# A change to a kernel

A Trainium2 kernel in Tile. Each change is traced through the code before it is run; then its result is given, and at the end why.

## The inputs

From the reference program:

~~~python
D_MODEL = 1024
BATCH = 1
SEQ = 1024
DEPTH = 2
A_HEADS = 4
A_DK = 64
A_DV = 128
B_HEADS = 4
B_DK = 128
B_DV = 128
B_CONV = 5
C_WIDTH = 512
C_CONV = 31
D_HEADS = 8
D_DH = 64
D_GROUPS = ((128, 1), (512, 4), (2048, 16))
REL_BUCKETS = 32
REL_MAX_DIST = 1024
CHUNK = 64
EPS = 1e-6
NEG = -1e30
MIX_EVEN = A_HEADS * A_DV + B_HEADS * B_DV
MIX_ODD = C_WIDTH + D_HEADS * D_DH
B_QKV = B_HEADS * (2 * B_DK + B_DV)
EVEN_SPLITS = (A_HEADS * A_DK, A_HEADS * A_DK, A_HEADS * A_DV, A_HEADS * A_DV, 4 * A_HEADS, B_QKV, 4 * B_HEADS, MIX_EVEN)
ODD_SPLITS = (C_WIDTH, C_WIDTH, D_HEADS * D_DH, D_HEADS * D_DH, D_HEADS * D_DH, MIX_ODD)
EVEN_IN = sum(EVEN_SPLITS)
ODD_IN = sum(ODD_SPLITS)
N_EVEN = (DEPTH + 1) // 2
N_ODD = DEPTH // 2
kernel_name = 'bidir_hybrid_mlstm_gdn_conformer_dilated'
_drawn_inputs = setup_inputs
def setup_inputs(seed: int = 0) -> dict:
    key = jax.random.key(seed)
    ks = jax.random.split(key, 24)
    f32 = jnp.float32
    def nrm(k, shape, sd):
        return jax.random.normal(k, shape, f32) * sd
    forget_b = jnp.linspace(3.0, 6.0, A_HEADS, dtype=f32)
    m_gate_b = jnp.concatenate([nrm(ks[6], (N_EVEN, 2, A_HEADS), 0.1), forget_b + nrm(ks[7], (N_EVEN, 2, A_HEADS), 0.1)], axis=1)
    dt = jnp.exp(jax.random.uniform(ks[8], (N_EVEN, 2, B_HEADS), f32, math.log(1e-3), math.log(1e-1)))
    dt_bias = dt + jnp.log(-jnp.expm1(-dt))
    a_log = jnp.log(jax.random.uniform(ks[9], (N_EVEN, 2, B_HEADS), f32, 1.0, 16.0))
    return {
        'x': nrm(ks[0], (BATCH, SEQ, D_MODEL), 1.0),
        'c': nrm(ks[1], (BATCH, D_MODEL), 1.0),
        'norm_g': 1.0 + nrm(ks[2], (DEPTH, D_MODEL), 0.02),
        'ada_w': nrm(ks[3], (DEPTH, D_MODEL, 3 * D_MODEL), D_MODEL ** -0.5),
        'ada_b': nrm(ks[4], (DEPTH, 3 * D_MODEL), 0.02),
        'ev_w_in': nrm(ks[5], (N_EVEN, D_MODEL, EVEN_IN), D_MODEL ** -0.5),
        'ev_m_gate_b': m_gate_b,
        'ev_dn_dt_bias': dt_bias,
        'ev_dn_a_log': a_log,
        'ev_dn_conv_w': nrm(ks[10], (N_EVEN, B_CONV, B_QKV), B_CONV ** -0.5),
        'ev_m_norm_g': 1.0 + nrm(ks[11], (N_EVEN, A_HEADS * A_DV), 0.02),
        'ev_dn_norm_g': 1.0 + nrm(ks[12], (N_EVEN, B_HEADS * B_DV), 0.02),
        'ev_w_out': nrm(ks[13], (N_EVEN, MIX_EVEN, D_MODEL), MIX_EVEN ** -0.5),
        'od_w_in': nrm(ks[14], (N_ODD, D_MODEL, ODD_IN), D_MODEL ** -0.5),
        'od_dw_w': nrm(ks[15], (N_ODD, C_CONV, C_WIDTH), C_CONV ** -0.5),
        'od_dw_b': nrm(ks[16], (N_ODD, C_WIDTH), 0.02),
        'od_ln_g': 1.0 + nrm(ks[17], (N_ODD, C_WIDTH), 0.02),
        'od_ln_b': nrm(ks[18], (N_ODD, C_WIDTH), 0.02),
        'od_w_out': nrm(ks[19], (N_ODD, MIX_ODD, D_MODEL), MIX_ODD ** -0.5),
        'rel_bias': nrm(ks[20], (REL_BUCKETS, D_HEADS), 0.5),
        'final_g': 1.0 + nrm(ks[21], (D_MODEL,), 0.02),
    }
def setup_inputs(seed=0):
    import zlib
    import numpy as np
    out = dict(_drawn_inputs(seed))
    spreads = {}
    factors = {'norm_g': 3.313,
     'ev_m_norm_g': 8.0,
     'ev_dn_norm_g': 8.0,
     'od_dw_b': 8.0,
     'od_ln_g': 8.0,
     'od_ln_b': 8.0,
     'final_g': 2.746}
    for name, (base, spread) in spreads.items():
        noise = np.random.default_rng([zlib.crc32(name.encode()), seed]).standard_normal(out[name].shape)
        drawn = base * np.exp(spread * noise) if base else spread * noise
        out[name] = jnp.asarray(drawn.astype(out[name].dtype))
    for name, factor in factors.items():
        out[name] = (out[name] * factor).astype(out[name].dtype)
    return out
~~~

## The kernel

This version passes the check below. Parts that the changes do not touch are left out, as marked.

~~~python
from contextlib import ExitStack
import numpy as np
import concourse.bass as bass
import concourse.tile as tile
from concourse import mybir
from concourse.masks import make_identity
from concourse._compat import with_exitstack
F32 = mybir.dt.float32
F32R = mybir.dt.float32r
AF = mybir.ActivationFunctionType
ALU = mybir.AluOpType
AX = mybir.AxisListType
PSUM = bass.MemoryType.PSUM
DRAM = bass.MemoryType.DRAM
P = 128
T = 1024
D = 1024
KT = 8
NCH = 8
EPS = 1e-6
NEG = -1e30
N1 = 383
N23 = 511
def t5_bucket(rel):
    n = np.abs(rel)
    large = 8 + (np.log(np.maximum(n, 1).astype(np.float32) / np.float32(8)) / np.float32(np.log(128.0)) * np.float32(8)).astype(np.int32)
    large = np.minimum(large, 15)
    return (rel > 0).astype(np.int32) * 16 + np.where(n < 8, n, large)
# ... lines 29 to 43 left out
def trunk(ctx, tc, x, c, norm_g, ada_w, ada_b, ev_w_in, ev_m_gate_b, ev_dn_dt_bias, ev_dn_a_log,
# ... lines 45 to 48 left out
    def pool(name, bufs, space=None):
        kw = {"space": space} if space is not None else {}
        return ctx.enter_context(tc.tile_pool(name=name, bufs=bufs, **kw))
    cst = pool("cst", 1)
    pg = pool("pg", 1)
    wk = pool("wk", 2)
# ... lines 55 to 57 left out
    psw = psw_s.enter_context(tc.tile_pool(name="psw", bufs=6, space=PSUM))
    def right(name, bufs):
        st = ExitStack()
        return st, st.enter_context(tc.tile_pool(name=name, bufs=bufs, side="right"))
    PAGES = {"h": 16, "a": 8, "k": 4, "b": 3}
    def page(name, shape=(P, T), dt=F32, tag="b"):
        return pg.tile(list(shape), dt, tag=tag, name=name, bufs=PAGES[tag])
    BANKS = {"t": 1, "A": 2, "B": 2, "C": 1}
    banks = {}
    def bank(name, shape=(P, 512), tag="t"):
        if not banks:
            return psw.tile(list(shape), F32, tag="w", name=name)
        return banks["pool"].tile(list(shape), F32, tag=tag, name=name, bufs=BANKS[tag])
    def ibank(name, shape=(P, 512)):
        return psi.tile(list(shape), F32, tag="in", name=name)
    def f(ap):
        return ap.bitcast(F32)
    def low():
        return tc.high_priority(-100000)
    def behind(ins, first):
        tc.add_manual_dep(ins, first.name, mybir.DependencyInfo(mybir.DependencyClass.NoSync, mybir.DependencyReason.DATA),
                          reason="issue order")
    pace = {"gen": None, "n": 0}
    TICKS = 7
    uid = [0]
    def nm(s):
        uid[0] += 1
        return f"{s}_{uid[0]}"
    def htile(name):
        return wk.tile([P, 512], F32, tag="h", name=nm(name), bufs=3)
    def half(hf):
        return slice(hf * 512, hf * 512 + 512)
    def mm(o, l, r, s, e):
        return nc.tensor.matmul(o, lhsT=l, rhs=r, start=s, stop=e).ins
    ident = cst.tile([P, P], F32, name="ident")
    make_identity(nc, ident)
    one = cst.tile([P, P], F32, name="one")
    nc.vector.memset(one, 1.0)
    expo = cst.tile([P, 2, 32], F32, name="expo")
    nc.vector.memset(expo[:, 0, :], -0.5)
    nc.vector.memset(expo[:, 1, :], 0.5)
    def powh(dst, src, n, pos=False):
        nc.gpsimd.tensor_tensor(out=dst, in0=src, in1=expo[:, 1 if pos else 0, 0:n], op=ALU.pow)
    def tr(o, i):
        k = i.shape[0]
        nc.tensor.transpose(o, i, ident[:k, :k])
    right_s, pst = right("pst", 1)
    vst = pst.tile([P, P], F32, name="vst")
    nc.vector.memset(vst, 0.0)
    def rows(r0, ap, n):
        nc.sync.dma_start(out=vst[r0:r0 + n, :], in_=ap)
# ... lines 109 to 112 left out
    def load_x(ti):
        xt = page(nm("x"), tag="a")
        nc.sync.dma_start(out=xt, in_=x[0, ti * P:(ti + 1) * P, :])
        xts.append(xt)
    def load_ada(l, c0):
        r = []
        for k2 in range(4):
            t_ = pst.tile([P, 2, 512], F32, tag="ada", name=nm("ada"), bufs=6)
            nc.sync.dma_start(out=t_, in_=ada_w[l, k2 * 256:k2 * 256 + 256, c0:c0 + 512].rearrange("(k p) c -> p k c", p=P))
            r.append(t_)
        return r
# ... lines 124 to 128 left out
    vec = cst.tile([P, P], F32, name="vec")
    b_ = bank("vecps")
    tr(b_[:, 0:P], vst)
    nc.vector.tensor_copy(out=vec, in_=b_[:, 0:P])
    C_C, C_NG, C_MG, C_DG, C_DWB, C_LG, C_LB, C_AB = 0, 8, 24, 28, 32, 36, 40, 44
    cs = cst.tile([P, 8], F32, name="cs")
# ... lines 135 to 137 left out
    modc = [cst.tile([P, 16], F32, name=f"modc{l}") for l in range(2)]
    gs = [cst.tile([P, 8], F32, name=f"gs{l}") for l in range(2)]
    def ada_sum(tiles, name):
        acc = htile(name)
        for k in range(KT):
            w_ = tiles[k // 2][:, k % 2, :]
            if k == 0:
                nc.vector.tensor_scalar(out=acc, in0=w_, scalar1=cs[:, 0:1], scalar2=None, op0=ALU.mult)
            else:
                nc.vector.scalar_tensor_tensor(out=acc, in0=w_, scalar=cs[:, k:k + 1], in1=acc, op0=ALU.mult, op1=ALU.add)
        return acc
    def ada_cols(l, acc, b0):
        ps = bank(nm("adaps"))
        for b in range(4):
            mm(ps[:, b:b + 1], acc[:, b * P:(b + 1) * P], one[:, 0:1], True, True)
        nc.vector.tensor_tensor(out=modc[l][:, b0:b0 + 4], in0=ps[:, 0:4], in1=vec[:, C_AB + 24 * l + b0:C_AB + 24 * l + b0 + 4], op=ALU.add)
    def fold(l, k0, n):
        nc.vector.scalar_tensor_tensor(out=gs[l][:, k0:k0 + n], in0=modc[l][:, 8 + k0:8 + k0 + n], scalar=1.0,
                                       in1=vec[:, C_NG + 8 * l + k0:C_NG + 8 * l + k0 + n], op0=ALU.add, op1=ALU.mult)
    def token_rms(xt, junk):
        ss = wk.tile([P, 1], F32, tag="ss", name=nm("ss"), bufs=4)
        r = wk.tile([P, 1], F32, tag="rr", name=nm("rr"), bufs=4)
        nc.scalar.activation(out=junk, in_=xt, func=AF.Square, scale=1.0 / 32.0, accum_out=ss)
        nc.vector.tensor_scalar(out=ss, in0=ss, scalar1=EPS, scalar2=None, op0=ALU.add)
        powh(r, ss, 1)
        return r
    def to_hT(l, xns, ks, hT):
        hhi, hlo = hT
        for k in ks:
            ps = bank(nm("hps"), tag="B")
            for i, xn in enumerate(xns):
                tr(ps[:, i * P:(i + 1) * P], xn[:, k * P:(k + 1) * P])
            h = htile("h")
            nc.scalar.activation(out=h, in_=ps, func=AF.Identity, scale=gs[l][:, k:k + 1], bias=modc[l][:, k:k + 1])
            nc.vector.tensor_copy(out=hhi[k], in_=h)
            nc.vector.tensor_tensor(out=hlo[k], in0=h, in1=f(hhi[k]), op=ALU.subtract)
    def alloc_hT(l, tags=("h", "h")):
        r = []
        for w, tag in zip(("hi", "lo"), tags):
            t = [page(nm(f"h{w}{l}"), (P, 2, 512), F32R, tag) for _ in range(4)]
            r.append([t[k // 2][:, k % 2, :] for k in range(KT)])
        return r
    def wsplit(w_ap, name):
        raw = wk.tile([P, KT, P], F32, tag="wraw", name=nm("wraw"))
        hi = wk.tile([P, KT, P], F32R, tag="whi", name=nm("whi"))
        lo = wk.tile([P, KT, P], F32R, tag="wlo", name=nm("wlo"))
        ld = nc.sync.dma_start(out=raw, in_=w_ap.rearrange("(k p) c -> p k c", p=P))
        if pace["gen"] is not None:
            pace["load"] = ld.ins
            pace["n"] += 1
            for i in range(TICKS):
                next(pace["gen"], None)
        nc.scalar.copy(out=hi, in_=raw)
        nc.gpsimd.tensor_tensor(out=lo, in0=raw, in1=f(hi), op=ALU.subtract)
        return hi, lo
    def prod(ps, w, hT_h, ks):
        (hi, lo), (hhi, hlo) = w, hT_h
        for k in ks:
            mm(ps, hi[:, k, :], hhi[k], k == 0, False)
            mm(ps, hi[:, k, :], hlo[k], False, False)
            pace["mm"] = mm(ps, lo[:, k, :], hhi[k], False, k == KT - 1)
    def project(w, hT, name, use):
        for hf in range(2):
            ps = ibank(nm(name))
            prod(ps, w, hT[hf], range(KT))
            use(hf, ps)
    w0 = ev_w_in[0]
    def in0(c0, name, use):
        project(wsplit(w0[:, c0:c0 + P], name), hT, name, use)
    for ti in range(4):
        load_x(ti)
    ada = {}
    for c0 in (0, 1024):
        ada[c0] = load_ada(0, c0)
    wgr = pst.tile([P, KT, 32], F32, name="wgr")
    nc.sync.dma_start(out=wgr[:, :, 0:16], in_=w0[:, 1536:1552].rearrange("(k p) c -> p k c", p=P))
    nc.sync.dma_start(out=wgr[:, :, 16:32], in_=w0[:, 3088:3104].rearrange("(k p) c -> p k c", p=P))
    for ti in range(4, 8):
        load_x(ti)
    junk0 = page("junk0", tag="k")
    for ti in range(8):
# ... lines 219 to 229 left out
    nc.scalar.copy(out=wghi, in_=zg)
    nc.gpsimd.tensor_tensor(out=wglo, in0=zg, in1=f(wghi), op=ALU.subtract)
    group = [(wghi, wglo)] + [wsplit(w0[:, 2064 + h * P:2064 + h * P + P], "dk") for h in range(2)]
    hT = [alloc_hT(0) for _ in range(2)]
    gps = []
    for hf in range(2):
        to_hT(0, xts[hf * 4:hf * 4 + 4], range(4), hT[hf])
        gps.append([ibank(nm("first")) if hf == 0 and i < 2 else bank(nm("first")) for i in range(len(group))])
        for w_, ps in zip(group, gps[hf]):
            prod(ps, w_, hT[hf], range(4))
    for c0 in (512, 1536):
# ... lines 241 to 244 left out
    for hf in range(2):
        to_hT(0, xts[hf * 4:hf * 4 + 4], range(4, 8), hT[hf])
        for w_, ps in zip(group, gps[hf]):
            prod(ps, w_, hT[hf], range(4, 8))
    cwst = pst.tile([P, P], F32, name="cwst")
    nc.vector.memset(cwst, 0.0)
    nc.sync.dma_start(out=cwst[0:60, :], in_=ev_dn_conv_w[0].rearrange("j (r p) -> (j r) p", p=P))
    cw = cst.tile([P, 60], F32, name="cw")
    b_ = bank("cwps")
    tr(b_[:, 0:P], cwst)
    nc.vector.tensor_copy(out=cw, in_=b_[:, 0:60])
    gv = cst.tile([P, 6], F32, name="gv")
# ... lines 257 to 268 left out
    SELF, SELR = gv[:, 3:4], gv[:, 4:5]
    kT = [page(f"kT{h}", tag="k") for h in range(4)]
    kt_d = dr.tile([T, 4, P], F32, name="kt_d")
    vt_d = dr.tile([T, 4, P], F32, name="vt_d")
    ssk = cst.tile([P, NCH, 4], F32, name="ssk")
    ssq = cst.tile([P, NCH, 4], F32, name="ssq")
    ivr = cst.tile([P, NCH, 4], F32, name="ivr")
    def conv_in():
        xp = page(nm("xp"), (P, T + 4))
        nc.gpsimd.memset(xp[:, 0:2], 0.0)
        nc.gpsimd.memset(xp[:, T + 2:T + 4], 0.0)
        return xp, lambda hf, ps: nc.scalar.copy(out=xp[:, 2 + hf * 512:514 + hf * 512], in_=ps)
    def conv5(xp, cidx, y):
        w_ = lambda j: cw[:, j * 12 + cidx:j * 12 + cidx + 1]
        nc.vector.tensor_scalar(out=y, in0=xp[:, 0:T], scalar1=w_(0), scalar2=None, op0=ALU.mult)
        for j in range(1, 5):
            nc.vector.scalar_tensor_tensor(out=y, in0=xp[:, j:j + T], scalar=w_(j), in1=y, op0=ALU.mult, op1=ALU.add)
        nc.scalar.activation(out=xp[:, 0:T], in_=y, func=AF.Tanh, scale=0.5)
        nc.vector.scalar_tensor_tensor(out=y, in0=xp[:, 0:T], scalar=1.0, in1=y, op0=ALU.add, op1=ALU.mult)
    def squares(b_, ss, q, h):
        junk = wk.tile([P, P], F32, tag="junk", name=nm("junk"))
        for i in range(4):
            nc.scalar.activation(out=junk, in_=b_[:, i * P:(i + 1) * P], func=AF.Square,
                                 accum_out=ss[:, q * 4 + i, h:h + 1])
    def turn(src, q):
        b_ = bank(nm("turn"))
        for i in range(4):
            tr(b_[:, i * P:(i + 1) * P], src[:, (q * 4 + i) * P:(q * 4 + i + 1) * P])
        return b_
    def put_t(dst, t_, q, h):
        nc.sync.dma_start(out=dst[q * 512:q * 512 + 512, h, :].rearrange("(c p) d -> p c d", p=P),
                          in_=t_.rearrange("p (c d) -> p c d", d=P))
    def dn_k(h, xp):
        conv5(xp, 4 + h, kT[h])
        for q in range(2):
            b_ = turn(kT[h], q)
            squares(b_, ssk, q, h)
            t_ = htile("kt")
            nc.scalar.copy(out=t_, in_=b_)
            put_t(kt_d, t_, q, h)
    right_s.close()
    right_a, pa = right("pa", 1)
    g_row = dr.tile([2, D], F32, name="g_row")
    def modulation():
        for l, c0 in ((0, 2048), (0, 2560), (1, 0), (1, 1024), (1, 512), (1, 1536), (1, 2048), (1, 2560)):
            acc = pa.tile([P, 512], F32, tag="macc", name=nm("macc"), bufs=2)
            for k in range(KT):
                t_ = pa.tile([P, 512], F32, tag="ada", name=nm("ada"), bufs=2)
# ... lines 317 to 338 left out
    def rtile(name):
        return pr.tile([P, T], F32, name=name)
    Pg = rtile("Pg")
    for hf in range(2):
# ... lines 343 to 345 left out
        xp, use = conv_in()
        for hf in range(2):
# ... lines 348 to 354 left out
        xp, use = conv_in()
# ... lines 356 to 365 left out
    def set_reset(n, plain, at):
        for r_, pos in zip(rst, (0, P - 1)):
            nc.gpsimd.memset(r_[0:n], plain)
            nc.gpsimd.memset(ch3(r_)[0:n, :, pos:pos + 1], at)
# ... lines 370 to 373 left out
    def choose(dst, a, b, n):
        nc.vector.tensor_scalar(out=dst, in0=a, scalar1=SELF[0:n], scalar2=None, op0=ALU.mult)
        nc.vector.scalar_tensor_tensor(out=dst, in0=b, scalar=SELR[0:n], in1=dst, op0=ALU.mult, op1=ALU.add)
    def both(dst, src, op0, op1, n):
        nc.vector.tensor_tensor_scan(out=cF[0:n], data0=rst[0][0:n], data1=src, initial=0.0, op0=op0, op1=op1)
        nc.vector.tensor_tensor_scan(out=cB[0:n, ::-1], data0=rst[1][0:n, ::-1], data1=src[:, ::-1], initial=0.0, op0=op0, op1=op1)
        choose(dst, cF[0:n], cB[0:n], n)
    both(cs1, La, ALU.mult, ALU.add, P)
    tot = cst.tile([P, NCH], F32, name="tot")
# ... lines 383 to 387 left out
    bl = cst.tile([8, NCH], F32, name="bl")
# ... lines 389 to 393 left out
    amax = cst.tile([8, NCH], F32, name="amax")
    nc.vector.tensor_reduce(out=amax, in_=ch3(cs1)[0:8], axis=AX.X, op=ALU.max)
    MF = cst.tile([8, NCH + 1], F32, name="MF")
    MB = cst.tile([8, NCH + 1], F32, name="MB")
# ... lines 398 to 401 left out
    mprev = cst.tile([8, NCH], F32, name="mprev")
    choose(mprev, MF[:, 0:8], MB[:, 1:9], 8)
    muend = cst.tile([8, NCH], F32, name="muend")
    nc.vector.tensor_tensor(out=muend, in0=mprev, in1=amax, op=ALU.max)
    wold = cst.tile([8, NCH], F32, name="wold")
    nc.vector.tensor_tensor(out=wold, in0=mprev, in1=muend, op=ALU.subtract)
    nc.scalar.activation(out=wold, in_=wold, func=AF.Exp)
    def bc8(t_, r0=0):
        return t_[r0:r0 + 8, :].rearrange("p (c o) -> p c o", o=1).to_broadcast([8, NCH, P])
# ... lines 411 to 420 left out
    nmu_d = dr.tile([8, T], F32, name="nmu_d")
    wrow_d = dr.tile([8, T], F32, name="wrow_d")
    gc_d = dr.tile([8, T], F32, name="gc_d")
    wold_d = dr.tile([8, NCH], F32, name="wold_d")
    gl_d = dr.tile([8, NCH], F32, name="gl_d")
# ... lines 426 to 430 left out
    woldb = cst.tile([P, 2, 2, NCH], F32, name="woldb")
# ... lines 432 to 434 left out
    eglb = cst.tile([P, 8, NCH], F32, name="eglb")
    nc.sync.dma_start(out=eglb, in_=gl_d.rearrange("(o r) c -> o r c", o=1).to_broadcast([P, 8, NCH]))
    nc.scalar.activation(out=eglb, in_=eglb, func=AF.Exp)
    col1 = cst.tile([P, NCH, 32], F32, name="col1")
    col2 = cst.tile([P, NCH, 32], F32, name="col2")
# ... lines 440 to 445 left out
    kwf = cst.tile([P, NCH, 8], F32, name="kwf")
    nc.scalar.activation(out=kwf, in_=col2[:, :, 8:16], func=AF.Exp)
    flo = cst.tile([P, NCH, 8], F32, name="flo")
    nc.vector.tensor_tensor(out=flo, in0=col1[:, :, 8:16], in1=col2[:, :, 0:8], op=ALU.add)
    nc.scalar.activation(out=flo, in_=flo, func=AF.Exp, scale=-1.0)
    ngc = cst.tile([P, NCH, 8], F32, name="ngc")
    nc.vector.tensor_scalar(out=ngc, in0=col1[:, :, 24:32], scalar1=-1.0, scalar2=None, op0=ALU.mult)
    negE = cst.tile([P, NCH, 8], F32, name="negE")
    nc.scalar.activation(out=negE, in_=col1[:, :, 24:32], func=AF.Exp)
    nc.vector.tensor_scalar(out=negE, in0=negE, scalar1=-1.0, scalar2=None, op0=ALU.mult)
    kef = cst.tile([P, NCH, 8], F32, name="kef")
    nc.scalar.activation(out=kef, in_=col2[:, :, 24:32], func=AF.Exp)
    right_r.close()
    def sel_mask(ap, d):
        cm_, pat = (-1, 1) if d == 0 else (1, -1)
        nc.gpsimd.affine_select(out=ap, in_=ap, pattern=[[0, 4], [pat, P]], compare_op=ALU.is_ge, fill=NEG, base=0,
                                channel_multiplier=cm_)
    def brow(src, d, ch):
        return src[4 * d:4 * d + 4, ch * P:(ch + 1) * P].rearrange("(o h) l -> o h l", o=1).to_broadcast([P, 4, P])
    cc = cst.tile([P, NCH, 8], F32, name="cc")
    ncc = cst.tile([P, NCH, 8], F32, name="ncc")
    def dn_scales():
        nc.vector.tensor_scalar(out=ssk, in0=ssk, scalar1=4.0 * EPS, scalar2=None, op0=ALU.add)
        fl = lambda t_: t_.rearrange("p a b -> p (a b)")
        powh(fl(ivr), fl(ssk), 32, pos=True)
        nc.vector.tensor_scalar(out=ivr, in0=ivr, scalar1=0.5, scalar2=None, op0=ALU.mult)
        rec = cst.tile([P, NCH, 4], F32, name="rec")
        nc.vector.reciprocal(out=rec, in_=ssk)
        for d in range(2):
            nc.vector.tensor_tensor(out=cc[:, :, 4 * d:4 * d + 4], in0=bcol[:, :, 4 * d:4 * d + 4], in1=rec, op=ALU.mult)
        nc.vector.tensor_scalar(out=ncc, in0=cc, scalar1=-1.0, scalar2=None, op0=ALU.mult)
    def decays(B_, d, ch):
        sel_mask(B_, d)
        for h in range(4):
            nc.scalar.activation(out=B_[:, h, :], in_=B_[:, h, :], func=AF.Exp, bias=ngc[:, ch, 4 * d + h:4 * d + h + 1])
    nd_d = dr.tile([2, NCH, 4, P, P], F32, name="nd_d")
    xi_d = dr.tile([2, 2, NCH, 4, 64, 64], F32, name="xi_d")
    xt_d = dr.tile([2, 2, NCH, 4, 64, 64], F32, name="xt_d")
    def etile(tag):
        return wk.tile([P, 4, P], F32, tag=tag, name=nm("E"), bufs=2)
    def dn_system(ch):
        tcs = slice(ch * P, ch * P + P)
        KK = bank(nm("KK"), (P, 4, P), "B")
        for h in range(4):
            mm(KK[:, h, :], kT[h][:, tcs], kT[h][:, tcs], True, True)
        B_ = pn.tile([P, 8, P], F32, tag="N", name=nm("N"), bufs=4)
# ... lines 492 to 499 left out
    def dn_inverse(NL, pb):
        iv = lambda shape: pb.tile(shape, F32, tag="iv", name=nm("iv"), bufs=1)
# ... lines 502 to 530 left out
    qT_d = dr.tile([4, P, T], F32, name="qT_d")
    def dn_q(h):
        xp, use = conv_in()
        in0(1552 + h * P, "dq", use)
        y = page(nm("qT"))
        conv5(xp, h, y)
        nc.sync.dma_start(out=qT_d[h], in_=y)
        for q in range(2):
            squares(turn(y, q), ssq, q, h)
    def dn_v(h):
        xp, use = conv_in()
        in0(2576 + h * P, "dv", use)
        y = page(nm("vT"))
        conv5(xp, 8 + h, y)
        for q in range(2):
            b_ = turn(y, q)
            t_ = htile("vt")
            nc.vector.tensor_tensor(out=t_.rearrange("p (c d) -> p c d", d=P), in0=b_.rearrange("p (c d) -> p c d", d=P),
                                    in1=ivr[:, q * 4:q * 4 + 4, h:h + 1].to_broadcast([P, 4, P]), op=ALU.mult)
            put_t(vt_d, t_, q, h)
    gcol = cst.tile([P, 8], F32, name="gcol")
    nc.vector.tensor_scalar(out=gcol[:, 0:4], in0=vec[:, C_MG:C_MG + 4], scalar1=0.25, scalar2=None, op0=ALU.mult)
    nc.vector.tensor_scalar(out=gcol[:, 4:8], in0=vec[:, C_DG:C_DG + 4], scalar1=0.5, scalar2=None, op0=ALU.mult)
    mix_d = dr.tile([8, P, T], F32, name="mix_d")
    def gate_chunk(cidx):
        g_ = page(nm("zt"))
        def use_z(hf, ps):
            gh = g_[:, half(hf)]
            nc.scalar.activation(out=gh, in_=ps, func=AF.Tanh, scale=0.5)
            nc.vector.scalar_tensor_tensor(out=gh, in0=gh, scalar=1.0, in1=ps, op0=ALU.add, op1=ALU.mult)
            nc.scalar.mul(out=gh, in_=gh, mul=gcol[:, cidx:cidx + 1])
# ... lines 562 to 564 left out
            def use_mo(hf, ps):
                gh, uh = g_[:, half(hf)], u_[:, half(hf)]
                nc.scalar.activation(out=uh, in_=ps, func=AF.Tanh, scale=0.5)
                nc.vector.scalar_tensor_tensor(out=gh, in0=uh, scalar=1.0, in1=gh, op0=ALU.add, op1=ALU.mult)
# ... lines 569 to 577 left out
    NL = pb.tile([P, 64, 64], F32, name="NL")
# ... lines 579 to 595 left out
    oml_d = dr.tile([NCH, P, 4, P], F32, name="oml_d")
    mC = [None, None]
    seen1 = set()
    def mlstm_step(j):
        for d in range(2):
            ch = j if d == 0 else NCH - 1 - j
            tcs = slice(ch * P, ch * P + P)
            E = etile("Em")
# ... lines 604 to 614 left out
            if j > 0:
                qt = pm.tile([P, 2, P], F32, tag="qt", name=nm("qt"), bufs=1)
# ... lines 617 to 621 left out
            den = wk.tile([P, 2, 2], F32, tag="den", name=nm("den"))
# ... lines 623 to 648 left out
            if j < NCH - 1:
                kw = pm.tile([P, 4, 64], F32, tag="kw", name=nm("kw"), bufs=1)
# ... lines 651 to 659 left out
                if j == 0:
                    mC[d] = pm.tile([P, 2, P + 1], F32, tag=f"mC{d}", name=nm("mC"), bufs=1)
# ... lines 662 to 673 left out
    for cidx in range(4):
# ... lines 675 to 694 left out
    def dn_step(j):
        for d in range(2):
# ... lines 697 to 700 left out
            Y = pc.tile([P, 4, P], F32, tag="Y", name=nm("Y"))
# ... lines 702 to 705 left out
            aux = pc.tile([P, 2, 4, 64], F32, tag="aux", name=nm("aux"), bufs=3)
# ... lines 707 to 716 left out
            B_ = etile(("E", "Em")[d])
            nc.sync.dma_start(out=B_, in_=brow(gc_d, d, ch))
            if j > 0:
                qe = pc.tile([P, 4, P], F32, tag="qe", name=nm("qe"))
# ... lines 721 to 728 left out
            vv = pc.tile([P, 4, P], F32, tag="vv", name=nm("vv"))
# ... lines 730 to 747 left out
            if j < NCH - 1:
                ke = pc.tile([P, 4, P], F32, tag="ke", name=nm("ke"))
# ... lines 750 to 755 left out
                if j == 0:
                    Sst[d] = pc.tile([P, 4, P], F32, tag=f"S{d}", name=nm("S"), bufs=1)
# ... lines 758 to 770 left out
    def load_wout(w, gate, tags="h" * 16):
        his, los = [], []
        for k in range(KT):
            raw = wk.tile([P, D], F32, tag="wraw", name=nm("woraw"))
            nc.sync.dma_start(out=raw, in_=w[k * P:(k + 1) * P, :])
            nc.vector.tensor_tensor(out=raw, in0=raw, in1=gate, op=ALU.mult)
            hi = page(nm("wohi"), dt=F32R, tag=tags[2 * k])
            lo = page(nm("wolo"), dt=F32R, tag=tags[2 * k + 1])
            nc.scalar.copy(out=hi, in_=raw)
            (nc.gpsimd, nc.vector)[k % 2].tensor_tensor(out=lo, in0=raw, in1=f(hi), op=ALU.subtract)
            his.append(hi)
            los.append(lo)
        return his, los
    def out_tile(m, wo, use):
        his, los = wo
        hi = wk.tile([P, KT, P], F32R, tag="whi", name=nm("mhi"))
        lo = wk.tile([P, KT, P], F32R, tag="wlo", name=nm("mlo"))
        nc.scalar.copy(out=hi, in_=m)
        nc.vector.tensor_tensor(out=lo, in0=m, in1=f(hi), op=ALU.subtract)
        for hf in range(2):
            ps = ibank(nm("y"))
            s_ = half(hf)
            for k in range(KT):
                mm(ps, hi[:, k, :], his[k][:, s_], k == 0, False)
                mm(ps, hi[:, k, :], los[k][:, s_], False, False)
                mm(ps, lo[:, k, :], his[k][:, s_], False, k == KT - 1)
            use(hf, ps)
    rq2 = cst.tile([P, NCH, 4], F32, name="rq2")
    rqs = cst.tile([P, NCH, 4], F32, name="rqs")
# ... lines 800 to 802 left out
    def mix0(ti):
        ss = wk.tile([P, 2, 8], F32, tag="hss", name=nm("hss"))
        junk = wk.tile([P, P], F32, tag="junk", name=nm("junk"))
# ... lines 806 to 815 left out
        n_ = wk.tile([P, 8, P], F32, tag="wraw", name=nm("n"))
# ... lines 817 to 827 left out
    x1_d = dr.tile([T, D], F32, name="x1_d")
    rs1 = cst.tile([P, NCH], F32, name="rs1")
    kept = {}
    mixed = []
    def out0(ti, pool_, after):
        if pool_ is None:
            xt = page(nm("x"))
        else:
            xt = pool_.tile([P, D], F32, tag="xo", name=nm("x"), bufs=5)
        nc.sync.dma_start(out=xt, in_=x[0, ti * P:(ti + 1) * P, :])
        def use(hf, ps):
            s_ = half(hf)
            nc.vector.tensor_tensor(out=xt[:, s_], in0=ps, in1=xt[:, s_], op=ALU.add)
        m_ = mixed.pop(0)
# ... lines 842 to 851 left out
    def half1(hf):
        r = []
        for ti in range(4 * hf, 4 * hf + 4):
            if ti not in kept:
                xt = pd.tile([P, D], F32, tag="xo", name=nm("x"), bufs=5)
                nc.sync.dma_start(out=xt, in_=x1_d[ti * P:(ti + 1) * P, :])
                nc.vector.tensor_scalar(out=xt, in0=xt, scalar1=rs1[:, ti:ti + 1], scalar2=None, op0=ALU.mult)
                kept[ti] = xt
            r.append(kept[ti])
        to_hT(1, r, range(KT), hT1[hf])
    wo = g0 = None
    marks = [dn_step(j) for j in range(NCH)]
    for cidx in range(4, 8):
        last_gate = gate_chunk(cidx)
    with tc.issue_after(last_gate):
        g0 = pc.tile([P, D], F32, name="g0", bufs=1)
        nc.sync.dma_start(out=g0, in_=g_row[0:1].to_broadcast([P, D]))
        wo = load_wout(ev_w_out[0], g0)
        mixed.append(mix0(3))
        for ti, after in ((3, 4), (4, 2), (2, 1)):
# ... lines 872 to 881 left out
    oh = pd.tile([P, N1 + N23], F32, name="oh", bufs=1)
    nc.sync.dma_start(out=oh[0:32], in_=onehot)
    sn = pd.tile([P, N1 + N23], F32, name="sn", bufs=1)
    nc.sync.dma_start(out=sn[0:8], in_=seen.to_broadcast([8, N1 + N23]))
    rb = pd.tile([32, 8], F32, name="rb", bufs=1)
    nc.sync.dma_start(out=rb, in_=rel_bias)
    for a0, n in ((0, N1), (N1, N23)):
        b_ = bank(nm("rbps"))
# ... lines 890 to 892 left out
    nb_d = dr.tile([8, N1 + N23], F32, name="nb_d")
    nc.sync.dma_start(out=nb_d, in_=sn[0:8])
    z_d = dr.tile([2, 8, P * 513], F32, name="z_d")
# ... lines 896 to 900 left out
    for ti, after in ((1, 0), (0, 5)):
# ... lines 902 to 904 left out
    for ti, after in ((5, 6), (6, 7), (7, None)):
# ... lines 906 to 908 left out
    hT = hT1
    if upto == 5:
        for ti in range(8):
# ... lines 912 to 922 left out
    w1 = od_w_in[0]
    def in1(c0, name, use):
        project(wsplit(w1[:, c0:c0 + P], name), hT, name, use)
    right_e, pe = right("pe", 2)
    cw1 = pe.tile([P, 124], F32, tag="cw1", name="cw1", bufs=1)
    st = pe.tile([P, P], F32, tag="bias", name="cw1st", bufs=1)
    nc.sync.dma_start(out=st[0:124], in_=od_dw_w[0].rearrange("j (r p) -> (j r) p", p=P))
    b_ = bank("cw1ps")
    tr(b_[:, 0:124], st[0:124])
    nc.vector.tensor_scalar(out=cw1, in0=b_[:, 0:124], scalar1=0.5, scalar2=None, op0=ALU.mult)
    lnv = wk.tile([P, 4, 4], F32, tag="lnv", name="lnv", bufs=1)
    for i, (col, sc) in enumerate(((C_LG, 0.5), (C_LB, 0.5), (C_LG, 0.25), (C_LB, 0.25))):
        nc.vector.tensor_scalar(out=lnv[:, i, :], in0=vec[:, col:col + 4], scalar1=sc, scalar2=None, op0=ALU.mult)
    ones = pe.tile([P, P], F32, name="ones", bufs=1)
    nc.vector.memset(ones, 1.0 / 512.0)
    epsc = cst.tile([P, 1], F32, name="epsc")
    nc.vector.memset(epsc, EPS)
    def glu(cidx):
        u_ = page(nm("gbt"))
        xp = page(nm("xp31"), (P, T + 30), tag="h")
        nc.gpsimd.memset(xp[:, 0:15], 0.0)
        nc.gpsimd.memset(xp[:, T + 15:T + 30], 0.0)
        in1(512 + cidx * P, "gb", lambda hf, ps: nc.scalar.activation(out=u_[:, half(hf)], in_=ps, func=AF.Tanh, scale=0.5))
        in1(cidx * P, "ga", lambda hf, ps: nc.vector.scalar_tensor_tensor(
            out=xp[:, 15 + hf * 512:527 + hf * 512], in0=u_[:, half(hf)], scalar=1.0, in1=ps, op0=ALU.add, op1=ALU.mult))
        return xp
    def conv31(cidx, xp):
        y = us[cidx]
        w_ = lambda j: cw1[:, j * 4 + cidx:j * 4 + cidx + 1]
        nc.vector.tensor_scalar(out=y, in0=xp[:, 0:T], scalar1=w_(0), scalar2=vec[:, C_DWB + cidx:C_DWB + cidx + 1],
                          op0=ALU.mult, op1=ALU.add)
        for j in range(1, 31):
            nc.vector.scalar_tensor_tensor(out=y, in0=xp[:, j:j + T], scalar=w_(j), in1=y, op0=ALU.mult, op1=ALU.add)
        return y
    def layer_norm():
        for hf in range(2):
            s_ = half(hf)
            sm = htile("sm")
            nc.gpsimd.tensor_tensor(out=sm, in0=us[0][:, s_], in1=us[1][:, s_], op=ALU.add)
            for i in range(2, 4):
                nc.gpsimd.tensor_tensor(out=sm, in0=sm, in1=us[i][:, s_], op=ALU.add)
            b_ = ibank(nm("mean"))
            mm(b_, ones, sm, True, True)
            for i in range(4):
                nc.vector.tensor_tensor(out=us[i][:, s_], in0=us[i][:, s_], in1=b_, op=ALU.subtract)
            sq = [htile("sq") for i in range(2)]
            for i in range(4):
                nc.scalar.activation(out=sq[min(i, 1)], in_=us[i][:, s_], func=AF.Square)
                if i:
                    nc.gpsimd.tensor_tensor(out=sq[0], in0=sq[0], in1=sq[1], op=ALU.add)
            v_ = ibank(nm("var"))
            mm(v_, ones, sq[0], True, True)
            rs = htile("rstd")
            nc.scalar.activation(out=rs, in_=v_, func=AF.Ln, bias=epsc)
            nc.scalar.activation(out=rs, in_=rs, func=AF.Exp, scale=-0.5)
            for i in range(4):
                u_ = us[i][:, s_]
                nc.vector.tensor_tensor(out=u_, in0=u_, in1=rs, op=ALU.mult)
                th = htile("th")
                nc.scalar.activation(out=th, in_=u_, func=AF.Tanh, scale=lnv[:, 0, i:i + 1], bias=lnv[:, 1, i:i + 1])
                nc.scalar.activation(out=u_, in_=u_, func=AF.Identity, scale=lnv[:, 2, i:i + 1], bias=lnv[:, 3, i:i + 1])
                nc.vector.scalar_tensor_tensor(out=u_, in0=th, scalar=1.0, in1=u_, op0=ALU.add, op1=ALU.mult)
    od_d = [dr.tile([T, 132], F32, name=f"od_d{p_}") for p_ in range(4)]
    r4 = lambda t_: t_.rearrange("p (n r) -> p r n", r=4)
    def qkv(p_):
        tag = ("a", "h")[p_ % 2]
        qT_, kT_, vT_ = page(nm("aq"), tag=tag), page(nm("ak"), tag=tag), page(nm("av"))
        in1(1024 + p_ * P, "aq", lambda hf, ps: nc.scalar.mul(out=qT_[:, half(hf)], in_=ps, mul=-0.125))
        in1(1536 + p_ * P, "ak", lambda hf, ps: nc.scalar.copy(out=kT_[:, half(hf)], in_=ps))
        in1(2048 + p_ * P, "av", lambda hf, ps: nc.scalar.copy(out=vT_[:, half(hf)], in_=ps))
        v1 = pe.tile([P, 9, P], F32, tag="v1", name=nm("v1"))
        v2 = page(nm("v2"), (P, 8, P), tag=tag)
        b_ = ibank(nm("vps"), (P, 4, P))
        tr(b_[0:64, 0, :], vT_[:, 0:64])
        tr(b_[0:64, 1, :], vT_[:, 960:1024])
        nc.scalar.copy(out=v1[0:64, 0:9:8, :], in_=b_[0:64, 0:2, :])
        for j0, n in ((1, 4), (5, 3)):
            b_ = ibank(nm("vps"), (P, 4, P))
            for j in range(n):
                o_ = 64 + (j0 + j - 1) * P
                tr(b_[:, j, :], vT_[:, o_:o_ + P])
            nc.scalar.copy(out=v1[:, j0:j0 + n, :], in_=b_[:, 0:n, :])
        for q in range(2):
            b_ = ibank(nm("vps"), (P, 4, P))
            for j in range(4):
                i = q * 4 + j
                tr(b_[:, j, :], r4(vT_)[:, i // 2, (i % 2) * P:(i % 2) * P + P])
            nc.scalar.copy(out=v2[:, q * 4:q * 4 + 4, :], in_=b_)
        return qT_, kT_, v1, v2
    def attention(p_, t_in):
        qT_, kT_, v1, v2 = t_in
        bias = pe.tile([P, 2, 640], F32, tag="bias", name=nm("bias"), bufs=1)
# ... lines 1015 to 1018 left out
        o1 = page(nm("o1"), (P, 8, P), tag=("a", "h")[p_ % 2])
        st1 = wk.tile([P, 8, 4], F32, tag="st1", name=nm("st1"))
        for i in range(8):
# ... lines 1022 to 1024 left out
            o2 = wk.tile([P, 132], F32, tag="o2", name=nm("o2"))
            for e in range(2):
# ... lines 1027 to 1030 left out
                pt = wk.tile([P, 512], F32, tag=("E", "Em")[e], name=nm("pt"), bufs=2)
                PT = pe.tile([P, 4, P], F32, tag="PT", name=nm("PT"), bufs=4)
# ... lines 1033 to 1063 left out
                mm(ob[:, 0, e, :], PT[0:ks[0], 0, :], v1[0:ks[0], i, hp], True, False)
                mm(ob[:, 0, e, :], PT[0:ks[1], 1, :], v1[0:ks[1], i + 1, hp], False, True)
                mm(ob[:, 1, e, :], PT[:, 2, :], v2[:, i - hb, hp], True, False)
                mm(ob[:, 1, e, :], PT[:, 3, :], v2[:, i - hb + 1, hp], False, True)
            nc.scalar.copy(out=o1[:, i, :], in_=ob[:, 0].rearrange("p e d -> p (e d)"))
            nc.scalar.copy(out=o2[:, 0:P], in_=ob[:, 1].rearrange("p e d -> p (e d)"))
            nc.sync.dma_start(out=od_d[p_].rearrange("(h q r) d -> h r q d", h=2, r=4)[hb, i // 2], in_=o2)
            yield
        n2 = pe.tile([P, 8, 132], F32, tag="n2", name=nm("n2"), bufs=1)
        nc.sync.dma_start(out=n2, in_=od_d[p_].rearrange("(i q) d -> q i d", q=P))
        yield o1, st1, n2
    def combine(o1, st1, n2):
        w = wk.tile([P, 2, 8, 2], F32, tag="cw_", name=nm("w"), bufs=1)
        dn = wk.tile([P, 2, 8, 2], F32, tag="cd_", name=nm("dn"), bufs=1)
        mlo = wk.tile([P, 8, 2], F32, tag="cm_", name=nm("mlo"), bufs=1)
        nc.vector.tensor_tensor(out=mlo, in0=st1[:, :, 2:4], in1=n2[:, :, 130:132], op=ALU.min)
        nc.vector.tensor_tensor(out=w[:, 0], in0=mlo, in1=st1[:, :, 2:4], op=ALU.subtract)
        nc.vector.tensor_tensor(out=w[:, 1], in0=mlo, in1=n2[:, :, 130:132], op=ALU.subtract)
        nc.scalar.activation(out=w, in_=w, func=AF.Exp)
        nc.vector.tensor_tensor(out=dn[:, 0], in0=w[:, 0], in1=st1[:, :, 0:2], op=ALU.mult)
        nc.vector.tensor_tensor(out=dn[:, 1], in0=w[:, 1], in1=n2[:, :, 128:130], op=ALU.mult)
        nc.vector.tensor_tensor(out=mlo, in0=dn[:, 0], in1=dn[:, 1], op=ALU.add)
        nc.vector.reciprocal(out=mlo, in_=mlo)
        for g in range(2):
            nc.vector.scalar_tensor_tensor(out=w[:, g], in0=w[:, g], scalar=0.5, in1=mlo, op0=ALU.mult, op1=ALU.mult)
        wb = lambda g: w[:, g].rearrange("p i (e o) -> p i e o", o=1).to_broadcast([P, 8, 2, 64])
        v4 = lambda t_: t_.rearrange("p i (e d) -> p i e d", e=2)
        nc.gpsimd.tensor_tensor(out=v4(n2[:, :, 0:P]), in0=v4(n2[:, :, 0:P]), in1=wb(1), op=ALU.mult)
        nc.gpsimd.tensor_tensor(out=v4(o1), in0=v4(o1), in1=wb(0), op=ALU.mult)
        nc.gpsimd.tensor_tensor(out=o1, in0=o1, in1=n2[:, :, 0:P], op=ALU.add)
        oT = page(nm("oT"))
        for q in range(2):
            b_ = ibank(nm("oTps"), (P, 4, P))
            for j in range(4):
                tr(b_[:, j, :], o1[:, q * 4 + j, :])
            nc.scalar.copy(out=oT[:, half(q)], in_=b_.rearrange("p a b -> p (a b)"))
        return oT
    mix1_d = dr.tile([8, P, T], F32, name="mix1_d")
    zt_d = dr.tile([8, P, T], F32, name="zt_d")
    def zgate(j):
        g_ = page(nm("zt"))
        def use(hf, ps):
            gh = g_[:, half(hf)]
            nc.scalar.activation(out=gh, in_=ps, func=AF.Tanh, scale=0.5)
            nc.vector.scalar_tensor_tensor(out=gh, in0=gh, scalar=1.0, in1=ps, op0=ALU.add, op1=ALU.mult)
        in1(2560 + j * P, "z1", use)
        nc.sync.dma_start(out=zt_d[j], in_=g_)
    def gated(j, src):
        g_ = page(nm("zr"))
        nc.sync.dma_start(out=g_, in_=zt_d[j])
        nc.gpsimd.tensor_tensor(out=g_, in0=g_, in1=src, op=ALU.mult)
        nc.sync.dma_start(out=mix1_d[j], in_=g_)
    xps = [glu(cidx) for cidx in range(4)]
    us = [page(nm("u"), tag="h") for cidx in range(4)]
    ins = qkv(0)
    for cidx in range(2):
        conv31(cidx, xps[cidx])
    parts, oTs = None, []
    for p_ in range(4):
        steps = attention(p_, ins)
        for i in range(3):
            next(steps)
        if p_ == 2:
            layer_norm()
        if p_ > 0:
            oT = combine(*parts)
            gated(3 + p_, oT)
        for parts in steps:
            pass
        if p_ == 0:
            for j in (2, 3):
                conv31(j, xps[j])
        if p_ == 0:
            for j in (4, 0):
                zgate(j)
        elif p_ == 1:
            for j in (5, 1):
                zgate(j)
        elif p_ == 2:
            for j in (6, 2):
                zgate(j)
        else:
            for j in (7, 3):
                zgate(j)
        if p_ < 3:
            ins = qkv(p_ + 1)
        if p_ == 2:
            gated(0, us[0])
            gated(1, us[1])
        if p_ == 3:
            gated(2, us[2])
            gated(3, us[3])
    gated(7, combine(*parts))
    right_e.close()
    right_f, pf = right("pf", 1)
    g1 = pf.tile([P, D], F32, tag="g1", name="g1")
    nc.sync.dma_start(out=g1, in_=g_row[1:2].to_broadcast([P, D]))
    wo = load_wout(od_w_out[0], g1, "kkkk" + "h" * 12)
    fg = pf.tile([P, D], F32, tag="fg", name="fg")
    nc.sync.dma_start(out=fg, in_=final_g.rearrange("(o d) -> o d", o=1).to_broadcast([P, D]))
    for ti in range(NCH):
        t_s = slice(ti * P, ti * P + P)
        xt = pf.tile([P, D], F32, tag="x1t", name=nm("x1t"), bufs=2)
        nc.sync.dma_start(out=xt, in_=x1_d[t_s, :])
        m_ = page(nm("m1"), (P, 8, P))
        nc.sync.dma_start(out=m_, in_=mix1_d[:, :, t_s].rearrange("c p t -> p c t"))
        x2 = pf.tile([P, D], F32, tag="x2", name=nm("x2"), bufs=2)
        def use(hf, ps):
            s_ = half(hf)
            nc.vector.tensor_tensor(out=x2[:, s_], in0=ps, in1=xt[:, s_], op=ALU.add)
        out_tile(m_, wo, use)
        r = token_rms(x2, xt)
        nc.vector.scalar_tensor_tensor(out=x2, in0=x2, scalar=r, in1=fg, op0=ALU.mult, op1=ALU.mult)
        nc.sync.dma_start(out=out[0, t_s, :], in_=x2)
    right_f.close()
_INS = ["x", "c", "norm_g", "ada_w", "ada_b", "ev_w_in", "ev_m_gate_b", "ev_dn_dt_bias", "ev_dn_a_log",
        "ev_dn_conv_w", "ev_m_norm_g", "ev_dn_norm_g", "ev_w_out", "od_w_in", "od_dw_w", "od_dw_b", "od_ln_g",
        "od_ln_b", "od_w_out", "rel_bias", "final_g"]
_CONSTS = ["sel", "onehot", "seen"]
_OUTS = [((1, 1024, 1024), "float32")]
def kernel(**inputs):
    import concourse.bacc as bacc
    from concourse.bass_utils import run_bass_kernel_spmd
    nc = bacc.Bacc("TRN2", target_bir_lowering=False, num_devices=1)
    arrays, args = {}, []
    given = {n: np.ascontiguousarray(inputs[n]) for n in _INS}
    given.update(consts())
    for name in _INS + _CONSTS:
        a = given[name]
        arrays[f"in_{name}_dram"] = a
        args.append(nc.dram_tensor(f"in_{name}_dram", a.shape, mybir.dt.from_np(a.dtype), kind="ExternalInput").ap())
    for i, (shape, dtype) in enumerate(_OUTS):
        dt = mybir.dt.from_np(np.dtype(dtype))
        args.append(nc.dram_tensor(f"out_{i}_dram", shape, dt, kind="ExternalOutput").ap())
# ... lines 1198 to 1202 left out
~~~

## The check

Each version is built for the chip and then run in the instruction-level simulator with its race detector on. The run must end, and the outputs must be finite and agree with the reference within bounds. A version can fail by a data race, a semaphore race, a deadlock, NaN or inf, wrong values, a read of memory that it has not written, or a refusal by the build. The simulator fills memory that was never written with NaN and refuses most reads of bytes that still belong to an earlier tile. Tile gives a tile its slot at its first write; tiles of one tag take their slots in the order in which the code first writes them, while other ready work may be reordered; a deadlock over slots is found when the kernel is built. The race detector takes semaphore waits and drains, with what follows from them, as order. Queue order serves between TensorE's matmuls and transposes, except in the row-tile case below; on another engine it does not order a compute instruction's write after an earlier compute instruction's read, whatever the distance. It also counts as data races, when nothing orders them, two engines on one PSUM bank and 32-partition quadrant, reads included; two matmuls from different row tiles of one tiling mode into one bank and quadrant; and two Pool instructions in which different Q7 cores both read or both write the same 16 partitions, the cores being counted from each operand's start partition. A wait on an engine's compute instruction covers its earlier compute instructions. Most reads of SBUF or PSUM bytes last written under another tensor's name are refused, padding included.

## Change 1, to the kernel above

~~~diff
--- before.py
+++ after.py
@@ -942,9 +942,15 @@
         xp = page(nm("xp31"), (P, T + 30), tag="h")
         nc.gpsimd.memset(xp[:, 0:15], 0.0)
         nc.gpsimd.memset(xp[:, T + 15:T + 30], 0.0)
-        in1(512 + cidx * P, "gb", lambda hf, ps: nc.scalar.activation(out=u_[:, half(hf)], in_=ps, func=AF.Tanh, scale=0.5))
-        in1(cidx * P, "ga", lambda hf, ps: nc.vector.scalar_tensor_tensor(
-            out=xp[:, 15 + hf * 512:527 + hf * 512], in0=u_[:, half(hf)], scalar=1.0, in1=ps, op0=ALU.add, op1=ALU.mult))
+        wb, wa = [wsplit(w1[:, c0 + cidx * P:c0 + cidx * P + P], "g") for c0 in (512, 0)]
+        for hf in range(2):
+            ps = ibank(nm("gb"))
+            prod(ps, wb, hT[hf], range(KT))
+            nc.scalar.activation(out=u_[:, half(hf)], in_=ps, func=AF.Tanh, scale=0.5)
+            ps = ibank(nm("ga"))
+            prod(ps, wa, hT[hf], range(KT))
+            nc.vector.scalar_tensor_tensor(out=xp[:, 15 + hf * 512:527 + hf * 512], in0=u_[:, half(hf)], scalar=1.0, in1=ps,
+                                           op0=ALU.add, op1=ALU.mult)
         return xp
     def conv31(cidx, xp):
         y = us[cidx]
@@ -955,21 +961,29 @@
             nc.vector.scalar_tensor_tensor(out=y, in0=xp[:, j:j + T], scalar=w_(j), in1=y, op0=ALU.mult, op1=ALU.add)
         return y
     def layer_norm():
+        sms = []
         for hf in range(2):
             s_ = half(hf)
             sm = htile("sm")
             nc.gpsimd.tensor_tensor(out=sm, in0=us[0][:, s_], in1=us[1][:, s_], op=ALU.add)
             for i in range(2, 4):
                 nc.gpsimd.tensor_tensor(out=sm, in0=sm, in1=us[i][:, s_], op=ALU.add)
+            sms.append(sm)
+        yield
+        for hf in range(2):
+            s_ = half(hf)
             b_ = ibank(nm("mean"))
-            mm(b_, ones, sm, True, True)
+            mm(b_, ones, sms[hf], True, True)
             for i in range(4):
                 nc.vector.tensor_tensor(out=us[i][:, s_], in0=us[i][:, s_], in1=b_, op=ALU.subtract)
+        for hf in range(2):
+            s_ = half(hf)
             sq = [htile("sq") for i in range(2)]
             for i in range(4):
                 nc.scalar.activation(out=sq[min(i, 1)], in_=us[i][:, s_], func=AF.Square)
                 if i:
                     nc.gpsimd.tensor_tensor(out=sq[0], in0=sq[0], in1=sq[1], op=ALU.add)
+            yield
             v_ = ibank(nm("var"))
             mm(v_, ones, sq[0], True, True)
             rs = htile("rstd")
@@ -982,6 +996,8 @@
                 nc.scalar.activation(out=th, in_=u_, func=AF.Tanh, scale=lnv[:, 0, i:i + 1], bias=lnv[:, 1, i:i + 1])
                 nc.scalar.activation(out=u_, in_=u_, func=AF.Identity, scale=lnv[:, 2, i:i + 1], bias=lnv[:, 3, i:i + 1])
                 nc.vector.scalar_tensor_tensor(out=u_, in0=th, scalar=1.0, in1=u_, op0=ALU.add, op1=ALU.mult)
+        for j in range(4):
+            gated(j, us[j])
     od_d = [dr.tile([T, 132], F32, name=f"od_d{p_}") for p_ in range(4)]
     r4 = lambda t_: t_.rearrange("p (n r) -> p r n", r=4)
     def qkv(p_):
@@ -1072,7 +1088,7 @@
         n2 = pe.tile([P, 8, 132], F32, tag="n2", name=nm("n2"), bufs=1)
         nc.sync.dma_start(out=n2, in_=od_d[p_].rearrange("(i q) d -> q i d", q=P))
         yield o1, st1, n2
-    def combine(o1, st1, n2):
+    def combine(o1, st1, n2, tags, bank_):
         w = wk.tile([P, 2, 8, 2], F32, tag="cw_", name=nm("w"), bufs=1)
         dn = wk.tile([P, 2, 8, 2], F32, tag="cd_", name=nm("dn"), bufs=1)
         mlo = wk.tile([P, 8, 2], F32, tag="cm_", name=nm("mlo"), bufs=1)
@@ -1091,13 +1107,14 @@
         nc.gpsimd.tensor_tensor(out=v4(n2[:, :, 0:P]), in0=v4(n2[:, :, 0:P]), in1=wb(1), op=ALU.mult)
         nc.gpsimd.tensor_tensor(out=v4(o1), in0=v4(o1), in1=wb(0), op=ALU.mult)
         nc.gpsimd.tensor_tensor(out=o1, in0=o1, in1=n2[:, :, 0:P], op=ALU.add)
-        oT = page(nm("oT"))
+        yield
+        oT = page(nm("oT"), tag=tags)
         for q in range(2):
-            b_ = ibank(nm("oTps"), (P, 4, P))
+            b_ = bank_(nm("oTps"), (P, 4, P))
             for j in range(4):
                 tr(b_[:, j, :], o1[:, q * 4 + j, :])
             nc.scalar.copy(out=oT[:, half(q)], in_=b_.rearrange("p a b -> p (a b)"))
-        return oT
+        yield oT
     mix1_d = dr.tile([8, P, T], F32, name="mix1_d")
     zt_d = dr.tile([8, P, T], F32, name="zt_d")
     def zgate(j):
@@ -1113,68 +1130,91 @@
         nc.sync.dma_start(out=g_, in_=zt_d[j])
         nc.gpsimd.tensor_tensor(out=g_, in0=g_, in1=src, op=ALU.mult)
         nc.sync.dma_start(out=mix1_d[j], in_=g_)
+    def mix_split(m, n):
+        hi = wk.tile([P, KT, P], F32R, tag="whi", name=nm("mhi"))
+        lo = wk.tile([P, KT, P], F32R, tag="wlo", name=nm("mlo"))
+        nc.scalar.copy(out=hi[:, 0:n], in_=m)
+        nc.vector.tensor_tensor(out=lo[:, 0:n], in0=m, in1=f(hi[:, 0:n]), op=ALU.subtract)
+        return [(hi[:, k, :], lo[:, k, :]) for k in range(n)]
     xps = [glu(cidx) for cidx in range(4)]
     us = [page(nm("u"), tag="h") for cidx in range(4)]
     ins = qkv(0)
     for cidx in range(2):
         conv31(cidx, xps[cidx])
-    parts, oTs = None, []
+    parts = None
+    fill = [(4, 0), (5, 1), (6, 7, 2, 3), ()]
     for p_ in range(4):
         steps = attention(p_, ins)
-        for i in range(3):
-            next(steps)
-        if p_ == 2:
-            layer_norm()
-        if p_ > 0:
-            oT = combine(*parts)
-            gated(3 + p_, oT)
-        for parts in steps:
-            pass
+        comb = combine(*parts, "b", ibank) if p_ else None
+        norm = layer_norm() if p_ == 2 else iter(())
+        for i, parts in enumerate(steps):
+            if i in (1, 3, 5, 6):
+                next(norm, None)
+            if comb and i == 2:
+                next(comb)
+            if comb and i == 4:
+                gated(3 + p_, next(comb))
         if p_ == 0:
             for j in (2, 3):
                 conv31(j, xps[j])
-        if p_ == 0:
-            for j in (4, 0):
-                zgate(j)
-        elif p_ == 1:
-            for j in (5, 1):
-                zgate(j)
-        elif p_ == 2:
-            for j in (6, 2):
-                zgate(j)
-        else:
-            for j in (7, 3):
-                zgate(j)
+        for j in fill[p_]:
+            zgate(j)
         if p_ < 3:
             ins = qkv(p_ + 1)
-        if p_ == 2:
-            gated(0, us[0])
-            gated(1, us[1])
-        if p_ == 3:
-            gated(2, us[2])
-            gated(3, us[3])
-    gated(7, combine(*parts))
+    g1 = page("g1")
+    nc.sync.dma_start(out=g1, in_=g_row[1:2].to_broadcast([P, D]))
+    wo = load_wout(od_w_out[0], g1, "kkkk" + "h" * 12)
+    comb = combine(*parts, "a", lambda name, shape: bank(name, shape, "B"))
+    next(comb)
+    oT = next(comb)
+    m7 = page("m7", tag="a")
+    nc.sync.dma_start(out=m7, in_=zt_d[7])
+    m7hi = page("m7hi", dt=F32R, tag="a")
+    m7lo = page("m7lo", dt=F32R, tag="a")
+    for hf in range(2):
+        s_ = half(hf)
+        nc.vector.tensor_tensor(out=m7[:, s_], in0=m7[:, s_], in1=oT[:, s_], op=ALU.mult)
+        nc.scalar.copy(out=m7hi[:, s_], in_=m7[:, s_])
+        nc.vector.tensor_tensor(out=m7lo[:, s_], in0=m7[:, s_], in1=f(m7hi[:, s_]), op=ALU.subtract)
+    accs = {}
+    def rows1(ti):
+        return slice(ti * P, ti * P + P)
+    def load_acc(ti):
+        accs[ti] = page(nm("acc"), tag="a")
+        nc.sync.dma_start(out=accs[ti], in_=x1_d[rows1(ti), :])
+        m_ = page(nm("m1"), (P, 7, P))
+        nc.sync.dma_start(out=m_, in_=mix1_d[0:7, :, rows1(ti)].rearrange("c p t -> p c t"))
+        return mix_split(m_, 7)
+    def add_out(ti, ms, k0):
+        his, los = wo
+        for hf in range(2):
+            ps = ibank(nm("y"))
+            s_ = half(hf)
+            for i, (hi, lo) in enumerate(ms):
+                k = k0 + i
+                mm(ps, hi, his[k][:, s_], i == 0, False)
+                mm(ps, hi, los[k][:, s_], False, False)
+                mm(ps, lo, his[k][:, s_], False, i == len(ms) - 1)
+            nc.vector.tensor_tensor(out=accs[ti][:, s_], in0=ps, in1=accs[ti][:, s_], op=ALU.add)
+    def last(ti):
+        return [(m7hi[:, rows1(ti)], m7lo[:, rows1(ti)])]
+    EARLY = 4
+    for ti in range(EARLY):
+        add_out(ti, load_acc(ti), 0)
     right_e.close()
     right_f, pf = right("pf", 1)
-    g1 = pf.tile([P, D], F32, tag="g1", name="g1")
-    nc.sync.dma_start(out=g1, in_=g_row[1:2].to_broadcast([P, D]))
-    wo = load_wout(od_w_out[0], g1, "kkkk" + "h" * 12)
     fg = pf.tile([P, D], F32, tag="fg", name="fg")
     nc.sync.dma_start(out=fg, in_=final_g.rearrange("(o d) -> o d", o=1).to_broadcast([P, D]))
-    for ti in range(NCH):
-        t_s = slice(ti * P, ti * P + P)
-        xt = pf.tile([P, D], F32, tag="x1t", name=nm("x1t"), bufs=2)
-        nc.sync.dma_start(out=xt, in_=x1_d[t_s, :])
-        m_ = page(nm("m1"), (P, 8, P))
-        nc.sync.dma_start(out=m_, in_=mix1_d[:, :, t_s].rearrange("c p t -> p c t"))
-        x2 = pf.tile([P, D], F32, tag="x2", name=nm("x2"), bufs=2)
-        def use(hf, ps):
-            s_ = half(hf)
-            nc.vector.tensor_tensor(out=x2[:, s_], in0=ps, in1=xt[:, s_], op=ALU.add)
-        out_tile(m_, wo, use)
-        r = token_rms(x2, xt)
-        nc.vector.scalar_tensor_tensor(out=x2, in0=x2, scalar=r, in1=fg, op0=ALU.mult, op1=ALU.mult)
-        nc.sync.dma_start(out=out[0, t_s, :], in_=x2)
+    def finish(ti):
+        a_ = accs[ti]
+        r = token_rms(a_, pf.tile([P, D], F32, tag="junk", name=nm("junk"), bufs=2))
+        nc.vector.scalar_tensor_tensor(out=a_, in0=a_, scalar=r, in1=fg, op0=ALU.mult, op1=ALU.mult)
+        nc.sync.dma_start(out=out[0, rows1(ti), :], in_=a_)
+    for ti in range(EARLY):
+        add_out(ti, last(ti), 7)
+        finish(ti)
+        add_out(EARLY + ti, load_acc(EARLY + ti) + last(EARLY + ti), 0)
+        finish(EARLY + ti)
     right_f.close()
 _INS = ["x", "c", "norm_g", "ada_w", "ada_b", "ev_w_in", "ev_m_gate_b", "ev_dn_dt_bias", "ev_dn_a_log",
         "ev_dn_conv_w", "ev_m_norm_g", "ev_dn_norm_g", "ev_w_out", "od_w_in", "od_dw_w", "od_dw_b", "od_ln_g",
~~~

### Trace

1. The diff, hunk by hunk.
   - `glu`: two `wsplit` calls up front (wk tags wraw/whi/wlo), then gb and ga alternate per half on `ibank`.
   - `layer_norm`: becomes a generator with three yields. Two `sm` htiles are live together, and it ends with `gated(j, us[j])` for j 0..3.
   - `combine`: becomes a generator with a tag and a bank function, yielding None and then `oT`.
   - `mix_split`: new, fills whi/wlo with n columns.
   - Main loop: `fill` table, with `norm` and `comb` advanced at chosen attention steps. The old gated(0..3) calls go.
   - Tail: `g1` is a "b" page and `load_wout` comes earlier. m7/m7hi/m7lo/acc are "a" pages, four early row tiles run, and then `finish`. Pool pf holds fg and junk.

2. `glu`. Tags wraw, whi and wlo have two slots each (wk is `pool("wk", 2)`). wb and wa take both. The next chunk's wb needs the old wb, whose last reader is the hf=1 gb product, already written in the code. `pace["gen"]` code in `wsplit` only issues extra work. Each `ps` gets a whole accumulation group, with start at k=0 and stop at k=7, before its reader. The ga reader takes one PSUM input and one SBUF input, which VectorE allows. `u_` of half hf is written before the ga read. This closes.

3. `layer_norm` htiles, three slots. First writes: sm0 s0, sm1 s1, sq0 s2, then sq1 wants s0, freed by the hf=0 mean matmul that is already written. rs wants s1, freed by the hf=1 mean matmul. th0 takes sq1's slot, th1 takes sq0's after the var matmul, and th2 takes th0's. rs lives through i=3. For hf=1, sq0 and sq1 wait only on earlier th and rs readers. No cycle of slots appears.

4. `norm` trips at p_=2. i=1 runs both sums. i=3 runs both means and the hf=0 squares. i=5 runs var and normalisation of hf=0 and the hf=1 squares. i=6 runs var and normalisation of hf=1 and then `for j in range(4): gated(j, us[j])`. Printed `attention` yields once per i of `range(8)` and once more at the end, so enumerate gives 0..8. Its partly omitted lines could add yields, but i=6 would still fall inside this loop. All four `next` calls are used and `us` is complete by then.

5. Who writes the gates that `gated` reads? `gated` does `nc.sync.dma_start(out=g_, in_=zt_d[j])`, and `zgate(j)` is the writer, `dma_start(out=zt_d[j], in_=g_)`. `fill = [(4, 0), (5, 1), (6, 7, 2, 3), ()]` runs after the whole `for i, parts in enumerate(steps)` loop of its p_.
   - p_=0 end: rows 4 and 0 written.
   - p_=1, i=4: `gated(4, ...)` reads row 4, written. End: rows 5 and 1 written.
   - p_=2, i=4: `gated(5, ...)` reads row 5, written.
   - p_=2, i=6: gated(0) and gated(1) read written rows. gated(2) and gated(3) read `zt_d[2]` and `zt_d[3]`, which nothing has written.
   - p_=2 end: only now are rows 6, 7, 2 and 3 written.

6. Can the scheduler save it? Dependencies come from access history in code order. The read of row 2 comes before its write, so the later `zgate(2)` is the one that waits, as a write after a read. The old code called gated(2) and gated(3) at p_=3, after zgate(2) at p_=2 and zgate(3) at p_=3, so that ordering is lost. `zt_d` is one DRAM tile under one name and rows 0, 1, 4 and 5 are already written. No printed line puts anything in rows 2 and 3 earlier. The read fetches 2 x 512 KiB of never-written DRAM, which is filled with NaN. The product goes to `mix1_d[2]` and `mix1_d[3]` and from there into every output row.

7. Could a build failure precede it? Tag "h", 16 slots, in the tail: his/los take 12 and o1 of p_=3 takes one. The q, k and v2 pages of p_=3 are finished, `us` is finished at p_=2, and the hT1 readers ended with qkv(3). 13 fit.
   Tag "a", 8 slots: oT, m7, m7hi and m7lo, then accs 0..3, make 8. accs 4 and 5 take the slots of oT and m7, whose last reads are the split lines. accs 6 follows finish(0) and accs 7 follows finish(4) or finish(1), all written earlier. This closes.
   Tag "b", 3 slots: g1, then one m1 page at a time, with g1's last reader in `load_wout`.

8. `combine`. Its arguments bind at `combine(*parts, ...)`, before `parts` is rebound by the loop. n2 (one slot) of the old pair is last read at i=2, and the new n2 comes after the eighth step. At i=4 `next(comb)` returns oT. In the tail, `bank(name, shape, "B")` matches the signature and has two slots. Whether the pool behind `banks` is still open lies in omitted lines.

9. Tail operands. `hi[:, 0:n]` with n=7 matches the (P,7,P) page. For later tiles `load_acc + last` has 8 entries at k=0..7, with m7 last. Early tiles take 7 entries and then one with k0=7, each a closed group with start and stop. Row 7 of the gates was written at p_=2, before m7 reads it. Row 6 is read at p_=3 after its write. x1_d is written by earlier code.

10. Space: pf drops g1, the x1t pair and the x2 pair and gains a junk pair, so it shrinks. `finish` uses acc as source and as output with the junk apart, and same-tile dependencies order these.

11. Forecast: slots and shapes close on the printed lines, so the build should succeed. The first failure met is certain on every schedule: at p_=2, step i=6, the loads of `zt_d[2]` and `zt_d[3]` come before any write of those rows. The consequence is NaN in the output, but the unwritten read comes first.

Verdict before the run: it reads memory that it has not written, or goes out of bounds (chance of passing: 3 in 100).

### Result

The version produced NaN or inf.

~~~text
NonfiniteError: zt_d_6984 has 131072 nan elements, 100%
~~~

## Trying a fix

Step 5 found it. The 131072 NaN elements of `zt_d_6984`, 100% of the access, are 128 x 1024: one row of `zt_d`, likely `zt_d[2]`, loaded by `gated(2, us[2])`. Rows 2 and 3 must be written before `p_ == 2`, which the `fill` table can supply.

~~~diff
--- before.py
+++ after.py
@@ -1143,5 +1143,5 @@
         conv31(cidx, xps[cidx])
     parts = None
-    fill = [(4, 0), (5, 1), (6, 7, 2, 3), ()]
+    fill = [(4, 0), (5, 1, 2, 3), (6, 7), ()]
     for p_ in range(4):
         steps = attention(p_, ins)
~~~

Rows 2 and 3 are now written at the end of `p_ == 1`, before `layer_norm` reads them; row 6 still precedes its read at `p_ == 3` and row 7 the tail. The moved `zgate` calls use only passing "b" pages and the weight slots, and `hT` is still live. The risk is the new order in the left-out lines, or a fault in the tail that the NaN stop hid; both look small. Chance of passing: 87 in 100.

The patched version passed the check.

The pass confirms that storing rows 2 and 3 a trip earlier is enough; the patched version was not run on a chip. It cures the fault and gives up only two `zgate` calls as work after the attention steps of `p_ == 2`. The try's "must be written before `p_ == 2`" is too strict: the stores need only stand before the loads in the code. Calling `gated(2, us[2])` and `gated(3, us[3])` after that trip's `zgate` calls would also put them in that order. The forecast's "use only" is false: `project` also takes PSUM tiles from `ibank`.

## Why change 1 failed

The rule comes from the account of the simulator under "The check": memory never written holds NaN. Before the change, `gated(2, us[2])` and `gated(3, us[3])` stood at the end of the `p_ == 3` trip, after `zgate(2)` and `zgate(3)`, so both loads waited for stores already in the code.

A chip would be harmed too (not run). By the code, the loads read whatever DRAM held, and the stale gates reach `mix1_d[2]`, `mix1_d[3]` and every output row.

The trace in hindsight. The cause was found. Step 5 decided it by listing which `zt_d` rows `fill` has written at each use, and step 6 rightly foretold that the never-written DRAM holds NaN. Step 11 is false in "but the unwritten read comes first", as something apart from the NaN: the reported event is the NaN content of `zt_d` itself, before any output. Recounted and correct: nine attention steps, four `next` calls on `norm`, 512 KiB per row, 13 "h" pages, 8 "a" pages. The result settles that the build accepts the slots and space. Step 8 left open whether the pool behind `banks` was still open; the patched version keeps those lines and passes, which settles that the `bank` call works there. Step 4 leaned on omitted `attention` lines only for extra yields. No second fault showed.

To carry over. When work moves into a generator that is advanced inside a loop, tabulate for each part of a buffer the trip, and the place within the trip, at which it is stored and at which it is loaded. Here the store and the load of rows 2 and 3 fell in the same trip, with the load first. A dependency tracker that follows code order cannot make an earlier load wait for a store written later.
